# A change to a kernel

A Trainium2 kernel in raw Bass for eight cores. Each change is traced through the code before it is run; then its result is given, and at the end why.

## The inputs

From the reference program:

~~~python
D_MODEL = 1024
BATCH = 8
SEQ = 2048
DEPTH = 2
DEC_BATCH = 128
DEC_SEQ = 4
PAST_LEN = 16384
PAGE_SIZE = 128
HEAD_DIM = 64
W_A = 3 * D_MODEL // 8
W_B = 3 * D_MODEL // 8
W_C = D_MODEL // 4
A_HEADS = W_A // HEAD_DIM
B_HEADS = W_B // HEAD_DIM
C_HEADS = W_C // HEAD_DIM
MIX_WIDTH = W_A + W_B + W_C
A_KERNEL = 31
B_KERNEL = 3
CHUNK = 128
EPS = 1e-6
SPLIT_SIZES = (W_A, W_A, W_A, W_B, W_B, W_B, W_B, W_C, W_C, W_C)
IN_WIDTH = sum(SPLIT_SIZES)
kernel_name = "hybrid_conformer_shortconv_chunkmlp_step"
def setup_inputs(seed: int = 0) -> dict:
    key = jax.random.key(seed)
    ks = jax.random.split(key, 20)
    f32 = jnp.float32
    nrm = lambda k, s: jax.random.normal(k, s, f32)
    return {
        "x_prompt": nrm(ks[0], (BATCH, SEQ, D_MODEL)),
        "x_sample": nrm(ks[1], (DEC_BATCH, DEC_SEQ, D_MODEL)),
        "state_a_conv": 0.5 * nrm(ks[2], (DEPTH, DEC_BATCH, A_KERNEL - 1, W_A)),
        "state_b_conv": 0.5 * nrm(ks[3], (DEPTH, DEC_BATCH, B_KERNEL - 1, W_B)),
        "norm_g": 1.0 + 0.05 * nrm(ks[4], (DEPTH, D_MODEL)),
        "w_in": nrm(ks[5], (DEPTH, D_MODEL, IN_WIDTH)) * D_MODEL ** -0.5,
        "a_conv_w": nrm(ks[6], (DEPTH, A_KERNEL, W_A)) * A_KERNEL ** -0.5,
        "a_conv_b": 0.02 * nrm(ks[7], (DEPTH, W_A)),
        "a_ln_g": 1.0 + 0.05 * nrm(ks[8], (DEPTH, W_A)),
        "a_ln_b": 0.02 * nrm(ks[9], (DEPTH, W_A)),
        "b_conv_w": nrm(ks[10], (DEPTH, B_KERNEL, W_B)) * B_KERNEL ** -0.5,
        "c_ln_g": 1.0 + 0.05 * nrm(ks[11], (DEPTH, W_C)),
        "c_ln_b": 0.02 * nrm(ks[12], (DEPTH, W_C)),
        "c_ws": nrm(ks[13], (DEPTH, C_HEADS, CHUNK, CHUNK)) * CHUNK ** -0.5,
        "c_bs": 1.0 + 0.1 * nrm(ks[14], (DEPTH, C_HEADS, CHUNK)),
        "w_out": nrm(ks[15], (DEPTH, MIX_WIDTH, D_MODEL)) * MIX_WIDTH ** -0.5,
        "final_g": 1.0 + 0.05 * nrm(ks[16], (D_MODEL,)),
    }
~~~

## The kernel

This version passes the check below. Parts that the changes do not touch are left out, as marked.

~~~python
import numpy as np
from contextlib import ExitStack
import concourse.bass as bass
import concourse.mybir as mybir
from concourse.bass_utils import run_bass_kernel_spmd
F32 = mybir.dt.float32
BF16 = mybir.dt.bfloat16
AF = mybir.ActivationFunctionType
ALU = mybir.AluOpType
NCORES = 8
D = 1024
INW = 3456
NCT = INW // 128
WA = 384
WC = 256
DEPTH = 2
SEQ = 2048
NSEG = 16
DSEQ = 4
NS = NSEG * DSEQ
KA = 31
KB = 3
NB = 512
NBLK = SEQ // NB
NT = NB // 128
EPS = 1e-6
CT_AV, CT_AG, CT_AZ = 0, 3, 6
CT_BH, CT_BB, CT_BC, CT_BZ = 9, 12, 15, 18
CT_CU, CT_CV, CT_CZ = 21, 23, 25
GROUPS = [(CT_AV, 3), (CT_AG, 3), (CT_CV, 2), (CT_BH, 3), (CT_BC, 3), (CT_BB, 3), (CT_BZ, 3), (CT_CU, 2),
          (CT_CZ, 2), (CT_AZ, 3)]
STAGED = GROUPS[:5]
AW = NB + 32
SW = 36
SFLAT = NSEG * SW
A4W = SFLAT
SBLK = (2, 1)
PH = (False, True)
HX = (KA - 1) // 2
EW = AW // 2
class Op:
    __slots__ = ("eng", "fn", "deps", "multi", "dma", "idx", "sig", "prewait")
    def __init__(self, eng, fn, multi, dma, idx):
        self.eng, self.fn, self.multi, self.dma, self.idx = eng, fn, multi, dma, idx
        self.deps = set()
        self.sig = None
        self.prewait = None
class Sched:
    COMPUTE = ("pe", "act", "dve", "pool")
    MAXV = 4000
    NDMA = {"sp": 40, "pool": 24, "act": 8}
    def __init__(self):
        self.ops = []
        self.lastw = {}
        self.rd = {}
    def add(self, eng, fn, reads=(), writes=(), multi=False, dma=False):
        op = Op(eng, fn, multi, dma, len(self.ops))
        psr = [k for k in reads if isinstance(k, tuple) and k[0] == "psb"]
        if psr:
            reads = [k for k in reads if not (isinstance(k, tuple) and k[0] == "psb")]
            writes = list(writes) + psr
        for k in reads:
            w = self.lastw.get(k)
            if w is not None:
                op.deps.add(w)
        for k in writes:
            w = self.lastw.get(k)
            if w is not None:
                op.deps.add(w)
            op.deps.update(self.rd.get(k, ()))
        for k in reads:
            self.rd.setdefault(k, []).append(op.idx)
        for k in writes:
            self.lastw[k] = op.idx
            self.rd[k] = []
        op.deps.discard(op.idx)
        self.ops.append(op)
        return op
    def emit(self, nc, stack, block):
# ... lines 80 to 101 left out
        def getsem(name):
            if name not in sems:
                sems[name] = stack.enter_context(nc.semaphore(name))
            return sems[name]
# ... lines 106 to 166 left out
def build_program():
    nc = bass.Bass("TRN2", target_bir_lowering=False)
    S = Sched()
    def din(name, shape):
        return nc.dram_tensor(name, shape, F32, kind="ExternalInput").ap()
    def dout(name, shape):
        return nc.dram_tensor(name, shape, F32, kind="ExternalOutput").ap()
# ... lines 174 to 177 left out
    st_bt = din("st_bt", [DEPTH, 128, 3 * NSEG * 2])
    gn = din("gn", [DEPTH + 1, D])
    gc = din("gc", [128, 8])
    w_in = din("w_in", [DEPTH, NCT, 128, 1024])
# ... lines 182 to 195 left out
    sa_n = dout("sa_n", [DEPTH, 128, 3 * NS])
    sb_n = dout("sb_n", [DEPTH, 128, 3 * NSEG * 2])
    sv_s = dout("sv_s", [DEPTH, NS, WC])
    w1s = nc.dram_tensor("w1s", [NCT, 128, 1024], BF16).ap()
    xs = nc.dram_tensor("xs", [SEQ, D], F32).ap()
    hs = nc.dram_tensor("hs", [SEQ + NS, D], BF16).ap()
    ad4 = nc.dram_tensor("ad4", [2, 32, 12, AW], BF16).ap()
    ad4s = nc.dram_tensor("ad4s", [32, 12, SFLAT], BF16).ap()
    adx = nc.dram_tensor("adx", [2, 3, 2, 128, EW], BF16).ap()
    ads = nc.dram_tensor("ads", [3, 2, 128, SFLAT // 2], BF16).ap()
    cbd = nc.dram_tensor("cbd", [2, 3, 2, 128, NB // 2], F32).ap()
    csd = nc.dram_tensor("csd", [3, 2, 128, NS // 2], F32).ap()
    lns = nc.dram_tensor("lns", [2, 2, NT, 128], F32).ap()
    stack = ExitStack()
    with stack:
        def sb(name, shape, dt=F32):
            return stack.enter_context(nc.sbuf_tensor(name, shape, dt))
# ... lines 213 to 216 left out
        h_tm = sb("h_tm", [128, NH, D], BF16)
        h_fm = [sb("h_fm%d" % i, [128, 8, NB], BF16) for i in range(2)]
        h_fs = sb("h_fs", [128, 8, NS], BF16)
        mix = sb("mix", [128, 8, NB], BF16)
        mix_s = sb("mix_s", [128, 8, NS], BF16)
        A4 = sb("A4", [128, 12, A4W], BF16)
        A4f = A4[:].rearrange("p g t -> p (g t)")
        A4p = A4f[:, 0:12 * AW].rearrange("p (g t) -> p g t", t=AW)
        A8 = A4f[:, 0:24 * EW].rearrange("p (g t) -> p g t", t=EW)
        A8s = A4f.rearrange("p (g t) -> p g t", g=24)
        W4 = sb("W4", [128, 12, 8, 32], BF16)
        W8 = W4[:].rearrange("p b m c -> p (b m c)").rearrange("p (g s c) -> p g s c", g=24, s=4)
        a_ext = sb("a_ext", [128, 3, AW], BF16)
        aph = a_ext[:].rearrange("p c (f x) -> p c f x", f=2)
        a_s = sb("a_s", [128, 3 * SFLAT], BF16)
        asph = a_s[:].rearrange("p (f n) -> p f n", f=2)
        z_ext = sb("z_ext", [128, 3, NB + 2], BF16)
        z_s = sb("z_s", [128, 3 * NSEG * 6], BF16)
        t1 = sb("t1", [128, N1, NB])
        bb = sb("bb", [128, 3, NB])
        tC = sb("tC", [128, 2, NB])
        cb = sb("cb", [128, 3, NB])
        cbh = sb("cbh", [128, 3, NB], BF16)
        sq = sb("sq", [128, 3, NB], BF16)
        mvb = sb("mvb", [128, 2, NB])
        lnr = sb("lnr", [128, 2, 128])
        vn_bf = sb("vn_bf", [128, NT, WC], BF16)
        g_a = sb("g_a", [128, D])
        g_b = sb("g_b", [128, D])
        id_bf = sb("id_bf", [128, 128], BF16)
# ... lines 247 to 282 left out
        NBANK = 8
        pb = [stack.enter_context(nc.psum_tensor("pb%d" % i, [128, 512], F32)) for i in range(NBANK)]
        ring = {"bank": 0, "x": 0, "h": 0, "t": 0, "c": 0}
        span = {"bank": NBANK}
        SB = NBANK - 1
        def turn(name, n):
            v = ring[name]
            ring[name] = (v + 1) % n
            return v
        def bank():
            v = ring["bank"] % span["bank"]
            ring["bank"] = v + 1
            return v
        def pk(b):
            return ("psb", b)
        def act(out, in_, fn, reads, writes, **kw):
            S.add("act", lambda e: e.activation(out=out, in_=in_, func=fn, **kw), reads=reads, writes=writes)
        def tt(out, a, b, op, reads, writes, eng="dve"):
            S.add(eng, lambda e: e.tensor_tensor(out=out, in0=a, in1=b, op=op), reads=reads, writes=writes)
        def ts(out, a, s1, s2, op0, op1, reads, writes, eng="dve"):
            if op1 is None:
                S.add(eng, lambda e: e.tensor_scalar(out, a, s1, None, op0), reads=reads, writes=writes)
            else:
                S.add(eng, lambda e: e.tensor_scalar(out, a, s1, s2, op0, op1), reads=reads, writes=writes)
        def stt(out, a, s, b, op0, op1, reads, writes):
            S.add("dve", lambda e: e.scalar_tensor_tensor(out=out, in0=a, scalar=s, in1=b, op0=op0, op1=op1),
                  reads=reads, writes=writes)
        def dma(q, out, in_, reads, writes):
            S.add(q, lambda e: e.dma_start(out=out, in_=in_), reads=reads, writes=writes, dma=True)
        def mm(out, lhsT, rhs, start, stop, reads, writes, **kw):
            S.add("pe", lambda e: e.matmul(out, lhsT, rhs, start=start, stop=stop, **kw), reads=reads, writes=writes)
        def v4(ap):
            return ap.rearrange("p (g i) -> p g i", i=DSEQ)
        def load_win(l, c0, n):
            staged = l == 1 and (c0, n) in STAGED
            src = (w1s if staged else w_in[l])[c0:c0 + n].rearrange("c p e -> p c e")
            dma("pool", w_in_sb[:, c0:c0 + n].rearrange("p c k e -> p c (k e)"), src,
                [("w1s", c) for c in range(c0, c0 + n)] if staged else [], [("win", c) for c in range(c0, c0 + n)])
        def load_wout(l, hf, after=()):
            dma("pool", w_out_sb[:, :, hf * 512:(hf + 1) * 512], w_out[l][:, :, hf * 512:(hf + 1) * 512], list(after),
                [("wout", hf)])
        def prestage(i, after):
            c0, n = STAGED[i]
            dma("pool", w1s[c0:c0 + n].rearrange("c p e -> p c e"), w_in[1, c0:c0 + n].rearrange("c p e -> p c e"),
                after, [("w1s", c) for c in range(c0, c0 + n)])
        def x_load(src, rows, q, reads=()):
            i = turn("x", NX)
            dma(q, xr[0:rows, i, :], src, list(reads), [("xr", i)])
            return i
# ... lines 332 to 342 left out
        def h_scale(i, rows, c, g, gk):
            ht = turn("h", NH)
            stt(h_tm[0:rows, ht, :], xr[0:rows, i, :], rs[0:rows, c:c + 1], g[0:rows, :], ALU.mult, ALU.mult,
                [("xr", i), ("rs", c), gk], [("htm", ht)])
            return ht
        def h_first(i, rows):
            return h_scale(i, rows, rms(i, rows), g_a, "g_a")
        def h_turn(ht, rows=128):
            bk = bank()
            view = pb[bk][:].bitcast(BF16).rearrange("p (k t) -> p k t", t=128)
            for k in range(8):
                S.add("pe", lambda e, k=k: e.transpose(view[:, k, 0:rows], h_tm[0:rows, ht, k * 128:(k + 1) * 128],
                                                       id_bf[0:rows, 0:rows]),
                      reads=[("htm", ht), "id_bf"], writes=[pk(bk)])
            return bk, view
        def h_out(turned, par, j, split):
            bk, view = turned
            dst = h_fm[par][:, :, j * 128:(j + 1) * 128]
            if not split:
                act(dst, view, AF.Copy, [pk(bk)], [("hfm", par, j), ("hfm", par, j, 1)])
                return
            act(dst[:, 0:4], view[:, 0:4], AF.Copy, [pk(bk)], [("hfm", par, j)])
            S.add("dve", lambda e: e.tensor_copy(dst[:, 4:8], view[:, 4:8]), reads=[pk(bk)], writes=[("hfm", par, j, 1)])
        def h_load(b):
            S.add("sp", lambda e: e.dma_start_transpose(out=h_fm[b % 2][:, :, :], in_=hs[b * NB:(b + 1) * NB, :]),
                  reads=[("hs", b * NT + j) for j in range(NT)], writes=hkeys(b), dma=True)
        def h_load_s():
            S.add("sp", lambda e: e.dma_start_transpose(out=h_fs[:, :, :], in_=hs[SEQ:SEQ + NS, :]),
                  reads=[("hs", 16)], writes=["hfs"], dma=True)
        def hkeys(b):
            return [("hfm", b % 2, j) for j in range(NT)] + [("hfm", b % 2, j, 1) for j in range(NT)]
        def proj(ct, b):
            bk = bank()
            for k in range(8):
                mm(pb[bk][:, :], w_in_sb[:, ct, k, :], h_fm[b % 2][:, k, :], k == 0, k == 7,
                   [("win", ct)] + hkeys(b), [pk(bk)])
            return bk
        def proj_s(ct, bk, off):
            for k in range(8):
                mm(pb[bk][:, off:off + NS], w_in_sb[:, ct, k, :], h_fs[:, k, :], k == 0, k == 7,
                   [("win", ct), "hfs"], [pk(bk)])
        def fill_a4(b):
            d = ad4[b % 2]
            for q in range(4):
                dma("sp", d.rearrange("k (c q) t -> q k c t", q=4)[q], a_ext[32 * q:32 * q + 32, :, :],
                    [("aext", c) for c in range(3)], [("ad4", b % 2, q)])
            n = 12 * AW - 3
            for j in range(4):
                dma("sp", A4f[32 * j:32 * j + 32, 0:n], d.rearrange("k g t -> k (g t)")[:, j:j + n],
                    [("ad4", b % 2, q) for q in range(4)], [("a4", q, j) for q in range(4)])
        def fq(ap):
            return ap.rearrange("p (q f) -> p f q", f=2)
        def store_a8(c, b):
            dma("sp", adx[b % 2, c].rearrange("f p x -> p f x"), aph[:, c], [("aext", c)], [("adx", b % 2, c)])
        def load_a8(src, w, keys):
            n = 8 * w - 3
            for f in range(2):
                sv = src[:, f].rearrange("c (k g) x -> k c (g x)", g=8)
                for i in range(4):
                    dst = A4f[64 * f + 16 * i:64 * f + 16 * i + 16, 0:24 * w].rearrange("p (c n) -> p c n", c=3)
                    dma("sp", dst[:, :, 0:n], sv[:, :, i:i + n], keys(f), [("a8", f, i)])
        def fill_a8(b):
            load_a8(adx[b % 2], EW, lambda f: [("adx", b % 2, c) for c in range(3)])
        def fill_a8_s():
            for f in range(2):
                dma("sp", ads[:, f].rearrange("c p n -> p c n"), asph[:, f].rearrange("p (c n) -> p c n", c=3),
                    ["as"], [("ads", f)])
            load_a8(ads, SFLAT // 2, lambda f: [("ads", f)])
        def copy_a4(i):
            q, j = divmod(i, 4)
            av = A4p.rearrange("p (c q) t -> p c q t", q=4)
            n = NB + 28
            dst, src = av[32 * j:32 * j + 32, :, q, 0:n], a_ext[32 * q:32 * q + 32, :, j:j + n]
            keys = [("aext", c) for c in range(3)]
            if i % 3:
                act(dst, src, AF.Copy, keys, [("a4", q, j)])
            else:
                S.add("dve", lambda e: e.tensor_copy(dst, src), reads=keys, writes=[("a4", q, j)])
        def fill_a4_s():
            for q in range(4):
                dma("sp", ad4s.rearrange("k (c q) t -> q k c t", q=4)[q],
                    a_s[32 * q:32 * q + 32, :].rearrange("p (c t) -> p c t", c=3), ["as"], [("ad4s", q)])
            n = 12 * SFLAT - 3
            for j in range(4):
                dma("sp", A4f[32 * j:32 * j + 32, 0:n], ad4s.rearrange("k g t -> k (g t)")[:, j:j + n],
                    [("ad4s", q) for q in range(4)], [("a4", q, j) for q in range(4)])
        def glu(c, l, bv, bg):
            t = turn("t", N1)
            act(t1[:, t, :], pb[bg][:, :], AF.Tanh, [pk(bg)], [("t1", t)], scale=0.5)
            if PH[l]:
                stt(aph[:, c, :, HX:HX + NB // 2], fq(t1[:, t, :]), 1.0, fq(pb[bv][:, :]), ALU.add, ALU.mult,
                    [("t1", t), pk(bv)], [("aext", c)])
                return t
            stt(a_ext[:, c, KA - 1:KA - 1 + NB], t1[:, t, :], 1.0, pb[bv][:, :], ALU.add, ALU.mult,
                [("t1", t), pk(bv)], [("aext", c)])
            return t
        def avg(l, b, smp, hook):
            sbk = SB
            for c in range(3):
                bv = proj(CT_AV + c, b)
                if smp:
                    proj_s(CT_AV + c, sbk, c * NS)
                bg = proj(CT_AG + c, b)
                if smp:
                    proj_s(CT_AG + c, sbk, 192 + c * NS)
                t = glu(c, l, bv, bg)
                if PH[l]:
                    store_a8(c, b)
                if b == NBLK - 1:
                    stt(a32p[:, c, :], t1[:, t, NB - KA + 1:NB], 1.0, pb[bv][:, NB - KA + 1:NB], ALU.add, ALU.mult,
                        [("t1", t), pk(bv)], ["a32p"])
                hook(c)
            if PH[l]:
                fill_a8(b)
            else:
                fill_a4(b)
            if b == NBLK - 1:
                ts(a32p[:], a32p[:], 0.5, None, ALU.mult, None, ["a32p"], ["a32p"])
                dma("sp", sa_p[l], a32p[:].rearrange("p c k -> p (c k)"), ["a32p"], [("sa_p", l)])
            if smp:
                act(th_s[:], pb[sbk][:, 192:384], AF.Tanh, [pk(sbk)], ["th_s"], scale=0.5)
                if PH[l]:
                    for f in range(2):
                        stt(asph[:, f].rearrange("p (g x) -> p g x", x=SW // 2)[:, :, HX:HX + 2], v4(th_s[:])[:, :, f::2], 1.0,
                            v4(pb[sbk][:, 0:192])[:, :, f::2], ALU.add, ALU.mult, ["th_s", pk(sbk)], ["as"])
                else:
                    asg = a_s[:].rearrange("p (g r) -> p g r", r=SW)[:, :, KA - 1:KA - 1 + DSEQ]
                    stt(asg, v4(th_s[:]), 1.0, v4(pb[sbk][:, 0:192]), ALU.add, ALU.mult, ["th_s", pk(sbk)], ["as"])
                stt(cb_s[:], th_s[:], 1.0, pb[sbk][:, 0:192], ALU.add, ALU.mult, ["th_s", pk(sbk)], ["cb_s"])
                ts(cb_s[:], cb_s[:], 0.5, None, ALU.mult, None, ["cb_s"], ["cb_s"])
                dma("sp", sa_n[l], cb_s[:], ["cb_s"], [("sa_n", l)])
        def cv(l, b, smp):
            bks = [bank(), bank()]
            wv = [w_in_sb[:, CT_CV:CT_CV + 2, k, :] for k in range(8)]
            wk = [("win", CT_CV), ("win", CT_CV + 1)]
            for j in range(NT):
                bk, off = bks[j // 2], (j % 2) * WC
# ... lines 480 to 484 left out
                S.add("dve", lambda e, bk=bk, off=off, j=j: e.bn_stats(st6[:, j, :], pb[bk][:, off:off + WC]),
                      reads=[pk(bk)], writes=[("st6", j)])
                S.add("dve", lambda e, j=j: e.bn_aggr(mv[:, j, :], st6[:, j, :]), reads=[("st6", j)], writes=["mv"])
            ts(rsc[:], mv[:, :, 1], 1.0, EPS, ALU.mult, ALU.add, ["mv"], ["rsc"], eng="pool")
            tt(rsc[:], rsc[:], nhalf[:, 0:NT], ALU.pow, ["rsc", "nhalf"], ["rsc"], eng="pool")
            if smp:
                sbk = bank()
                for k in range(8):
                    mm(pb[sbk][0:NS, 0:WC].rearrange("p (a e) -> p a e", a=2), h_fs[:, k, :], wv[k], k == 0, k == 7,
                       wk + ["hfs"], [pk(sbk)])
                S.add("dve", lambda e: e.bn_stats(st6_s[:], pb[sbk][0:NS, 0:WC]), reads=[pk(sbk)], writes=["st6_s"])
                S.add("dve", lambda e: e.bn_aggr(mv_s[:], st6_s[:]), reads=["st6_s"], writes=["mv_s"])
                ts(rsc_s[:], mv_s[:, 1:2], 1.0, EPS, ALU.mult, ALU.add, ["mv_s"], ["rsc_s"], eng="pool")
# ... lines 498 to 511 left out
                tt(ncv_s[:], ncv_s[:], tC[0:64, 0, WC:2 * WC], ALU.add, ["ncv_s", ("tC", 0)], ["ncv_s"])
                dma("sp", sv_s[l], ncv_s[:], ["ncv_s"], [("sv_s", l)])
        def bhc(l, b, smp, norm, hook):
            sbk = SB
            for c in range(3):
                bh_ = proj(CT_BH + c, b)
                if smp:
                    proj_s(CT_BH + c, sbk, c * NS)
                bc_ = proj(CT_BC + c, b)
                if smp:
                    proj_s(CT_BC + c, sbk, 192 + c * NS)
                t = turn("t", N1)
                act(t1[:, t, :], pb[bh_][:, :], AF.Copy, [pk(bh_)], [("t1", t)])
                if c == 0:
                    norm()
                else:
                    zconv(l, c - 1)
                hook(c)
                tt(z_ext[:, c, 2:2 + NB], pb[bc_][:, :], t1[:, t, :], ALU.mult, [("t1", t), pk(bc_)], [("zext", c)])
                if b == NBLK - 1:
                    tt(z32p[:, c, :], pb[bc_][:, NB - 2:NB], t1[:, t, NB - 2:NB], ALU.mult, [("t1", t), pk(bc_)], ["z32p"])
            if b == NBLK - 1:
                dma("sp", sb_p[l], z32p[:].rearrange("p c k -> p (c k)"), ["z32p"], [("sb_p", l)])
            if smp:
                act(th_s[:], pb[sbk][:, 0:192], AF.Copy, [pk(sbk)], ["th_s"])
                zg = z_s[:].rearrange("p (g r) -> p g r", r=6)[:, :, 2:6]
                tt(zg, v4(pb[sbk][:, 192:384]), v4(th_s[:]), ALU.mult, ["th_s", pk(sbk)], ["zs"])
                tt(tC_s[:, 0:96].rearrange("p (g i) -> p g i", i=2), v4(pb[sbk][:, 192:384])[:, :, 2:4], v4(th_s[:])[:, :, 2:4],
                   ALU.mult, ["th_s", pk(sbk)], ["tC_s"])
                dma("sp", sb_n[l], tC_s[:, 0:96], ["tC_s"], [("sb_n", l)])
        def zconv(l, c):
            ts(bb[:, c, :], z_ext[:, c, 0:NB], colsA[:, l, c, 3:4], None, ALU.mult, None, [("zext", c), "colsA"],
               [("bb", c)])
            for k in (1, 2):
                stt(bb[:, c, :], z_ext[:, c, k:k + NB], colsA[:, l, c, 3 + k:4 + k], bb[:, c, :], ALU.mult, ALU.add,
                    [("zext", c), "colsA", ("bb", c)], [("bb", c)])
        def zconv_end(l, smp):
            S.add("dve", lambda e: e.tensor_copy(z_ext[:, :, 0:2], z_ext[:, :, NB:NB + 2]),
                  reads=[("zext", c) for c in range(3)], writes=[("zext", c) for c in range(3)])
            if smp:
                zv = z_s[:].rearrange("p (c g r) -> p c g r", c=3, r=6)
                bv = bb_s[:].rearrange("p (c g i) -> p c g i", c=3, i=DSEQ)
# ... lines 554 to 620 left out
        def shift_a(l):
            if PH[l]:
                av = a_ext[:].rearrange("p c (f x) -> p (c f) x", f=2)
                S.add("dve", lambda e: e.tensor_copy(av[:, :, 0:HX], av[:, :, NB // 2:NB // 2 + HX]),
                      reads=[("aext", c) for c in range(3)], writes=[("aext", c) for c in range(3)])
                return
            S.add("dve", lambda e: e.tensor_copy(a_ext[:, :, 0:KA - 1], a_ext[:, :, NB:NB + KA - 1]),
                  reads=[("aext", c) for c in range(3)], writes=[("aext", c) for c in range(3)])
        def bbz(l, b, c):
            b1, b2 = proj(CT_BB + c, b), proj(CT_BZ + c, b)
            return b1, b2
        def bbz_ew(c, b1, b2):
            t = turn("t", N1)
            act(t1[:, t, :], pb[b2][:, :], AF.Silu, [pk(b2)], [("t1", t)])
            tt(bb[:, c, :], pb[b1][:, :], bb[:, c, :], ALU.mult, [pk(b1), ("bb", c)], [("bb", c)])
            tt(mix[:, 3 + c, :], bb[:, c, :], t1[:, t, :], ALU.mult, [("bb", c), ("t1", t)], [("mix", 3 + c)])
        def bbz_s():
            sbk = SB
            for c in range(3):
                proj_s(CT_BB + c, sbk, c * NS)
                proj_s(CT_BZ + c, sbk, 192 + c * NS)
            act(th_s[:], pb[sbk][:, 192:384], AF.Silu, [pk(sbk)], ["th_s"])
            tt(bb_s[:], pb[sbk][:, 0:192], bb_s[:], ALU.mult, [pk(sbk), "bb_s"], ["bb_s"])
            tt(mix_s[:, 3:6, :].rearrange("p c t -> p (c t)"), bb_s[:], th_s[:], ALU.mult, ["bb_s", "th_s"], ["mixB_s"])
        def ln_rows(bk):
            for o, src, nm in ((0, cbh, "cbh"), (128, sq, "sq")):
                for c in range(3):
                    for j in range(NT):
                        mm(pb[bk][32 * j:32 * j + 32, o:o + 128], ones_bf[:, 0:32], src[:, c, j * 128:(j + 1) * 128],
                           c == 0, c == 2, ["ones_bf", (nm, c)], [pk(bk)], tile_position=(0, 32 * j))
# ... lines 651 to 658 left out
        def ln_mean(psm, psq, mean, var, bk, km, kv):
            act(mean, psm, AF.Copy, [pk(bk)], [km], scale=1.0 / WA)
            tt(var, mean, mean, ALU.mult, [km], [kv])
            stt(var, psq, 1.0 / WA, var, ALU.mult, ALU.subtract, [pk(bk), kv], [kv])
        def ln_rstd(var, kv):
            act(var, var, AF.Sqrt, [kv, "eps"], [kv], bias=eps_col[:, :], scale=1.0)
            S.add("dve", lambda e: e.reciprocal(var, var), reads=[kv], writes=[kv])
        def ln_spread(l, b):
            if PH[l]:
                dst = lns[b % 2].rearrange("a j t -> a (j t)").rearrange("a (f j t) -> f j a t", f=2, j=4)
                for f in range(2):
                    dma("sp", dst[f], lnr[16 * f:128:32, :, 0:64], ["lnm", "lnv"], [("lns", b % 2, f)])
            else:
                src = lnr[0:128:32]
                dma("sp", lns[b % 2].rearrange("a j t -> j a t"), src, ["lnm", "lnv"], [("lns", b % 2, f) for f in range(2)])
            dma("sp", mvb[:].rearrange("p a t -> p (a t)"), bass.AP(lns.tensor, (b % 2) * 2 * NB, [[0, 128], [1, 2 * NB]]),
                [("lns", b % 2, f) for f in range(2)], ["mvb"])
        def ln_apply(l, c):
            tt(cb[:, c, :], cb[:, c, :], mvb[:, 0, :], ALU.subtract, [("cb", c), "mvb"], [("cb", c)])
            tt(cb[:, c, :], cb[:, c, :], mvb[:, 1, :], ALU.mult, [("cb", c), "mvb"], [("cb", c)])
            act(cb[:, c, :], cb[:, c, :], AF.Silu, [("cb", c), "colsA"], [("cb", c)], bias=colsA[:, l, c, 2:3],
                scale=colsA[:, l, c, 1:2])
        def cuz(l, b, hc):
            b0 = bank()
            for j in range(NT):
                for hh in range(2):
                    h = 2 * hc + hh
                    mm(pb[b0][64 * hh:64 * hh + 64, j * 128:(j + 1) * 128], vn_bf[:, j, h * 64:(h + 1) * 64], wmT[:, h, :],
                       True, True, [("vn", j), "wmT"], [pk(b0)])
            b1, b2 = proj(CT_CU + hc, b), proj(CT_CZ + hc, b)
            tv = tC[:, hc, :].rearrange("p (j t) -> p j t", t=128)
            stt(tv, pb[b0][:, :].rearrange("p (j t) -> p j t", t=128), colsC[:, l, hc, 0:1],
                cbias[:, l, hc, :].unsqueeze(1).broadcast_to([128, NT, 128]), ALU.mult, ALU.add,
                [pk(b0), "colsC", ("cbias", l)], [("tC", hc)])
            tt(tC[:, hc, :], pb[b1][:, :], tC[:, hc, :], ALU.mult, [pk(b1), ("tC", hc)], [("tC", hc)])
            t = turn("t", N1)
            act(t1[:, t, :], pb[b2][:, :], AF.Silu, [pk(b2)], [("t1", t)])
            tt(mix[:, 6 + hc, :], tC[:, hc, :], t1[:, t, :], ALU.mult, [("tC", hc), ("t1", t)], [("mix", 6 + hc)])
        def cuz_s(l):
            sbk = SB
            for h in range(4):
                hc, hh = h // 2, h % 2
                mm(pb[sbk][64 * hh:64 * hh + 64, hc * NS:(hc + 1) * NS], vn_s[:, h * 64:(h + 1) * 64], wblk[:, h, :],
                   True, True, ["vn_s", "wblk"], [pk(sbk)])
            for hc in range(2):
                proj_s(CT_CU + hc, sbk, 128 + hc * NS)
                proj_s(CT_CZ + hc, sbk, 256 + hc * NS)
            for hc in range(2):
                stt(v4(tC_s[:, hc * NS:(hc + 1) * NS]), v4(pb[sbk][:, hc * NS:(hc + 1) * NS]), colsC[:, l, hc, 0:1],
                    cbias[:, l, hc, 0:DSEQ].unsqueeze(1).broadcast_to([128, NSEG, DSEQ]), ALU.mult, ALU.add,
                    [pk(sbk), "colsC", ("cbias", l)], ["tC_s"])
            tt(tC_s[:], pb[sbk][:, 128:256], tC_s[:], ALU.mult, [pk(sbk), "tC_s"], ["tC_s"])
            act(th_s[:, 0:128], pb[sbk][:, 256:384], AF.Silu, [pk(sbk)], ["th_s"])
            tt(mix_s[:, 6:8, :].rearrange("p c t -> p (c t)"), tC_s[:], th_s[:, 0:128], ALU.mult, ["tC_s", "th_s"],
               ["mixC_s"])
        def az(b, c):
            return proj(CT_AZ + c, b)
        def az_ew(l, c, bk):
# ... lines 717 to 723 left out
        def az_s():
            sbk = SB
            for c in range(3):
                proj_s(CT_AZ + c, sbk, c * NS)
            act(th_s[:], pb[sbk][:, 0:192], AF.Silu, [pk(sbk)], ["th_s"])
# ... lines 729 to 756 left out
        KORD = [3, 4, 5, 6, 7, 0, 1, 2]
        def o_mm(bk, hf, rows, lhs, keys, ks, start, stop):
            for k in ks:
                mm(pb[bk][0:rows, :], lhs(k), w_out_sb[:, k, hf * 512:(hf + 1) * 512], start and k == ks[0],
                   stop and k == ks[-1], keys(k) + [("wout", hf)], [pk(bk)])
        def o_add(bk, hf, rows, i):
            sl = slice(hf * 512, (hf + 1) * 512)
            tt(xr[0:rows, i, sl], pb[bk][0:rows, :], xr[0:rows, i, sl], ALU.add, [pk(bk), ("xr", i)], [("xr", i)])
        def o_tile(i, rows, lhs, keys):
            for hf in range(2):
                bk = bank()
                o_mm(bk, hf, rows, lhs, keys, KORD, True, True)
                o_add(bk, hf, rows, i)
# ... lines 770 to 783 left out
        def o_load(l, slot):
            if l == 0:
                return x_load(x_p[slot * 128:slot * 128 + 128, :], 128, "pool")
            return x_load(xs[slot * 128:slot * 128 + 128, :], 128, "pool", [("xs", slot)])
        def mix_p(j):
            return (lambda k: mix[:, k, j * 128:(j + 1) * 128]), (lambda k: [("mix", k)])
        def mix_smp():
            return (lambda k: mix_s[:, k, :]), (lambda k: ["mixB_s" if 3 <= k < 6 else ("mixC_s" if k >= 6 else "mixA_s")])
        def o_stage(l, b, ox, hooks, smp):
            done = None
            for j in range(NT):
                o_tile(ox[j], 128, *mix_p(j))
                fin = o_norm(l, b * NT + j, ox[j], 128)
                if j in hooks:
                    hooks[j]()
                if done:
                    done()
                done = fin
            if smp:
                o_tile(NX, NS, *mix_smp())
                done()
                done = o_norm(l, 16, NX, NS)
            done()
        def o_tail(l, b, ox):
            bks = [[bank(), bank()] for _ in range(2)]
            for ks, first, fin in ((KORD[0:5], True, False), (KORD[5:8], False, True)):
# ... lines 810 to 852 left out
        def build_w8(l, c, eng="dve"):
            S.add(eng, lambda e: e.tensor_tensor(
                out=W8[:, 8 * c:8 * c + 8].rearrange("p g s (k f) -> p (g s) k f", f=2),
                in0=id16[:].unsqueeze(1).unsqueeze(3).broadcast_to([128, 32, 16, 2]),
                in1=wcol[:, 64 * c:64 * c + 64].rearrange("p (n f) -> p n f", f=2).unsqueeze(2).broadcast_to([128, 32, 16, 2]),
                op=ALU.mult),
                reads=["wcol", "id16"], writes=[("w4", c)])
        def build_masks():
            tt(id16[:], id32[:, 0:16], id32[:, 16:32], ALU.add, ["id32"], ["id16"], eng="pool")
            tt(pm2[:, 0:8], id16[:, 0:8], id16[:, 8:16], ALU.add, ["id16"], ["pm2"], eng="pool")
            tt(pm2[:, 8:12], pm2[:, 0:4], pm2[:, 4:8], ALU.add, ["pm2"], ["pm2"], eng="pool")
            tt(pm2[:, 12:14], pm2[:, 8:10], pm2[:, 10:12], ALU.add, ["pm2"], ["pm2"], eng="pool")
            for dst, n, key in ((pm, 16, "pm"), (pms, 128, "pms")):
                ts(dst[:], pm2[:, 12:14].unsqueeze(2).broadcast_to([128, 2, n]), 2.0, None, ALU.mult, None, ["pm2"], [key],
                   eng="pool")
        def build_w(l, c, eng="dve"):
            if PH[l]:
                build_w8(l, c, eng)
            else:
                build_w4(l, c, eng)
        def load_wcol(l):
            if PH[l]:
                dma("sp", wcol[:], wc8[l], [], ["wcol"])
            else:
                dma("sp", wcol[:, 0:96], wc4[l], [], ["wcol"])
        def build_w4(l, c, eng="dve"):
            S.add(eng, lambda e: e.tensor_tensor(
                out=W4[:, 4 * c:4 * c + 4].rearrange("p b m c -> p (b m) c"),
                in0=id32[:].unsqueeze(1).broadcast_to([128, 32, 32]),
                in1=wcol[:, 32 * c:32 * c + 32].unsqueeze(2).broadcast_to([128, 32, 32]), op=ALU.mult),
                reads=["wcol", "id32"], writes=[("w4", c)])
        def load_mix(l):
            dma("sp", tC[:, 0, :], wst[l], [], [("tC", 0)])
            dma("sp", tC[0:64, 1, 0:256], wss[l], [], [("tC", 1)])
        def build_mix(l):
            tt(wmT[:], tC[:, 0, :].rearrange("p (h t) -> p h t", h=4), maskT[:].unsqueeze(1).broadcast_to([128, 4, 128]),
               ALU.mult, [("tC", 0), "maskT"], ["wmT"])
            tt(wblk[:], tC[0:64, 1, 0:256].rearrange("p (h t) -> p h t", h=4),
               maskT[0:64, 0:64].unsqueeze(1).broadcast_to([64, 4, 64]), ALU.mult, [("tC", 1), "maskT"], ["wblk"])
        def build_cbias(l):
            bk = bank()
            mm(pb[bk][:, :], ones_bf[:], wmT[:].rearrange("p h t -> p (h t)"), True, True, ["ones_bf", "wmT"], [pk(bk)])
            for h in range(4):
                hc, p0 = h // 2, 64 * (h % 2)
                stt(cbias[p0:p0 + 64, l, hc, :], pb[bk][p0:p0 + 64, h * 128:(h + 1) * 128], colsC[p0:p0 + 64, l, hc, 1:2],
                    cbias[p0:p0 + 64, l, hc, :], ALU.mult, ALU.add, [pk(bk), "colsC", ("cbias", l)], [("cbias", l)])
        def load_hist(l):
            cbk = [("cb", c) for c in range(3)]
            dma("sp", cb[:].rearrange("p c t -> p (c t)")[:, 0:3 * 480], st_at[l].rearrange("p c k -> p (c k)"), [], cbk)
            dma("sp", bb_s[:, 0:96], st_bt[l], [], ["bb_s"])
            dma("sp", tC[0:64, 0, :], bass.AP(cgb.tensor, l * 2 * WC, [[0, 64], [1, 2 * WC]]),
                [], [("tC", 0)])
            dma("sp", sa_o[l], st_a[l, :, DSEQ:KA - 1, :], [], [("sa_o", l)])
        def put_hist(l):
# ... lines 907 to 914 left out
            S.add("dve", lambda e: e.tensor_copy(z_s[:].rearrange("p (g r) -> p g r", r=6)[:, :, 0:2],
                                                 bb_s[:, 0:96].rearrange("p (g r) -> p g r", r=2)),
                  reads=["bb_s"], writes=["zs"])
        def g_row(dst, i, key):
            dma("sp", dst[:], bass.AP(gn.tensor, i * D, [[0, 128], [1, D]]), [], [key])
        for t_, v_, k_ in ((nhalf, -0.5, ["nhalf"]), (eps_col, EPS, ["eps"]), (id_bf, 0.0, ["id_bf"]),
# ... lines 921 to 935 left out
        def h_zero(j):
            ht = turn("h", NH)
            i, c = hx[j], cs[j]
            ts(h_tm[:, ht, :], xr[:, i, :], rs[:, c:c + 1], None, ALU.mult, None, [("xr", i), ("rs", c)], [("htm", ht)])
            bk, view = h_turn(ht)
            return bk, view
        def h_zero_out(j, turned):
            bk, view = turned
            tt(h_fm[0][:, :, j * 128:(j + 1) * 128], view, gcol[:].unsqueeze(2).broadcast_to([128, 8, 128]), ALU.mult,
               [pk(bk), "gcol"], [("hfm", 0, j), ("hfm", 0, j, 1)])
        def half(ct, bk, hf):
            for k in range(8):
                mm(pb[bk][:, hf * 256:(hf + 1) * 256], w_in_sb[:, ct, k, :], h_fm[0][:, k, hf * 256:(hf + 1) * 256],
                   k == 0, k == 7, [("win", ct), ("hfm", 0, 2 * hf), ("hfm", 0, 2 * hf + 1)], [pk(bk)])
        def first_avg():
            gb = {}
            def halves(c, hf):
                if hf == 0:
                    gb[c] = (bank(), bank())
                half(CT_AV + c, gb[c][0], hf)
                half(CT_AG + c, gb[c][1], hf)
# ... lines 957 to 966 left out
            glu(0, 0, *gb[0])
            if PH[0]:
                store_a8(0, 0)
            halves(1, 1)
            glu(1, 0, *gb[1])
            if PH[0]:
                store_a8(1, 0)
            halves(2, 0)
            halves(2, 1)
            glu(2, 0, *gb[2])
            if PH[0]:
                store_a8(2, 0)
                fill_a8(0)
        first_avg()
        load_win(0, CT_CV, 2)
        dma("sp", colsA[:].rearrange("p l c k -> p l (c k)"), cols.rearrange("l p k -> p l k"), [], ["colsA"])
        dma("sp", colsC[:].rearrange("p l c k -> p l (c k)"), colsc.rearrange("l p k -> p l k"), [], ["colsC"])
        load_wcol(0)
        dma("sp", cbias[:].rearrange("p l c k -> p l (c k)"), cbs_d.rearrange("l p k -> p l k"), [("hfm", 0, 3)],
            [("cbias", 0), ("cbias", 1)])
        load_mix(0)
        g_row(g_a, 0, "g_a")
        for a in range(4):
            S.add("pool", lambda e, a=a: e.affine_select(out=id32[:], in_=id32[:], pattern=[[-1, 32]],
                                                         compare_op=ALU.not_equal, fill=0.5, base=-32 * a,
                                                         channel_multiplier=1), reads=["id32"], writes=["id32"])
        build_masks()
        S.add("pool", lambda e: e.affine_select(out=maskT[:], in_=maskT[:], pattern=[[1, 128]], compare_op=ALU.is_ge,
                                                fill=0.0, base=0, channel_multiplier=-1), reads=["maskT"], writes=["maskT"])
        for c0, n in GROUPS[3:7]:
            load_win(0, c0, n)
        def x_tile(slot):
            return x_load(x_p[slot * 128:(slot + 1) * 128, :], 128, "pool")
        hx = [x_tile(NT + j) for j in range(NT)]
        for c0, n in GROUPS[7:]:
            load_win(0, c0, n)
        seq = [(l, b) for l in range(DEPTH) for b in range(NBLK)]
        pre = iter(range(len(STAGED)))
        a4i = iter(range(16))
        for idx, (l, b) in enumerate(seq):
            prev = seq[idx - 1] if idx else None
            nxt = seq[idx + 1] if idx + 1 < len(seq) else None
            smp = b == SBLK[l]
            pend = b == SBLK[l] + 1
            swap = l == 0 and b == NBLK - 1
            own_h = idx and nxt and nxt[0] == 0
            ox = []
            hts = []
            span["bank"] = NBANK - 1 if smp else NBANK
            def o_next():
                if prev:
                    ox.append(o_load(prev[0], prev[1] * NT + len(ox)))
            def chain(j, when):
                if when:
                    hts.append(h_first(hx[j], 128))
            def turn_out(j, when):
                if when:
                    h_out(h_turn(hts[j]), nxt[1] % 2, j, idx == 0)
            def avg_hook(c):
                chain(c, own_h)
                o_next()
                if c == 2:
                    turn_out(0, own_h)
# ... lines 1030 to 1055 left out
            def copies(n):
                if start and not PH[0]:
                    for _ in range(n):
                        copy_a4(next(a4i))
            copies(2)
            def bhc_hook(c):
                turn_out(c + 2, own_h and c < 2)
                copies(3)
# ... lines 1064 to 1069 left out
            if b == 0:
                build_cbias(l)
            def z_last():
                zconv(l, 2)
                zconv_end(l, smp)
            def conv_now():
                if PH[l]:
                    conv_ph(l, b)
                else:
                    conv(l)
                shift_a(l)
                if smp:
                    if PH[l]:
                        fill_a8_s()
                    else:
                        fill_a4_s()
                if b == NBLK - 1 and nxt:
                    S.add("dve", lambda e: e.memset(a_ext[:], 0.0), writes=[("aext", c) for c in range(3)])
            def rows():
                sbank = bank()
                n = 64 if PH[l] else 128
                if PH[l]:
                    ln_rows_ph(sbank)
                else:
                    ln_rows(sbank)
                ln_mean(pb[sbank][:, 0:n], pb[sbank][:, n:2 * n], lnr[:, 0, 0:n], lnr[:, 1, 0:n], sbank, "lnm", "lnv")
                ln_rstd(lnr[:, 1, 0:n], "lnv")
                ln_spread(l, b)
            if prev:
                o_stage(prev[0], prev[1], ox, {0: z_last, 1: conv_now, 2: rows}, pend)
            else:
                z_last()
            if b == NBLK - 1 and nxt:
                S.add("dve", lambda e: e.memset(z_ext[:, :, 0:2], 0.0), writes=[("zext", c) for c in range(3)])
            if prev and prev[0] != l:
                load_wout(1, 0)
                load_wout(1, 1)
            if l == 0 and idx and b + 2 < NBLK:
                hx = [x_tile((b + 2) * NT + j) for j in range(NT)]
            if l == 0 and b in (1, 2):
                for _ in range(3 if b == 1 else 2):
                    prestage(next(pre), ["mvb"])
            pbs = bbz(l, b, 0)
            bbz_ew(0, *pbs)
            copies(3)
            lead_s = l == 0 and b == SBLK[0] - 1
            if lead_s:
                hts.append(h_first(NX, NS))
            pbs = bbz(l, b, 1)
            bbz_ew(1, *pbs)
            copies(2)
            chain(0, start)
            if swap:
                build_w(1, 0, "pool")
            pbs = bbz(l, b, 2)
            bbz_ew(2, *pbs)
            chain(1, start)
            if lead_s:
                bk, view = h_turn(hts[-1], NS)
                act(h_fs[:], view[:, :, 0:NS], AF.Copy, [pk(bk)], ["hfs"])
            if not prev:
                conv_now()
            if smp:
                bbz_s()
            if swap:
                load_win(1, CT_BB, 3)
                load_win(1, CT_BZ, 3)
            cuz(l, b, 0)
            if not prev:
                rows()
            turn_out(0, start)
            chain(2, start)
            if swap:
                build_w(1, 1, "pool")
            if idx:
                ln_apply(l, 0)
            cuz(l, b, 1)
            turn_out(1, start)
            chain(3, start)
            if smp:
                cuz_s(l)
            if swap:
                load_win(1, CT_CU, 2)
                load_win(1, CT_CZ, 2)
                load_mix(1)
                build_w(1, 2, "pool")
            if idx:
                ln_apply(l, 1)
            zb = [az(b, 0), az(b, 1)]
            turn_out(2, start)
            zb.append(az(b, 2))
            if swap:
                load_win(1, CT_AZ, 3)
            turn_out(3, start)
            if start:
                hx = [x_tile(2 * NT + j) for j in range(NT)]
                load_wout(0, 0)
                load_wout(0, 1)
                g_row(g_b, 1, "g_b")
                ln_apply(l, 0)
                ln_apply(l, 1)
            ln_apply(l, 2)
            for c in range(3):
                az_ew(l, c, zb[c])
            if smp:
                az_s()
                if PH[l]:
                    conv_s_ph(l)
                else:
                    conv_s(l)
            if b == SBLK[l] - 1:
                load_hist(l)
            if l == 0 and b == NBLK - 1:
                g_row(g_a, 2, "g_a")
        ox = [o_load(1, (NBLK - 1) * NT + j) for j in range(NT)]
        o_tail(1, NBLK - 1, ox)
        with nc.Block() as block:
            S.emit(nc, stack, block)
    return nc
_CACHE = {}
def _get_program():
    if "nc" not in _CACHE:
        _CACHE["nc"] = build_program()
    return _CACHE["nc"]
def kernel(x_prompt, x_sample, state_a_conv, state_b_conv, norm_g, w_in, a_conv_w, a_conv_b, a_ln_g, a_ln_b,
# ... lines 1195 to 1198 left out
    def perm(a):
        a = f(a).copy()
        for l in range(DEPTH):
            if PH[l]:
                r = a[l].reshape(-1, 3, 16, 2, 4)
                a[l] = r.transpose(0, 1, 3, 4, 2).reshape(a[l].shape)
        return a
    def col3(a):
        return f(a).reshape(DEPTH, -1, 3, 128).transpose(0, 3, 2, 1)
# ... lines 1208 to 1212 left out
    az = slice(2 * WA, 3 * WA)
# ... lines 1214 to 1264 left out
    R = res.results
    def chan(a, n):
        return a.reshape(DEPTH, 128, 3, n).transpose(0, 3, 2, 1).reshape(DEPTH, n, WA)
# ... lines 1268 to 1279 left out
~~~

## The check

Each version is built for the chip and then run in the instruction-level simulator with its race detector on. The run must end, and the outputs must be finite and agree with the reference within bounds. A version can fail by a data race, a semaphore race, a deadlock, NaN or inf, wrong values, a read of memory that it has not written, or a refusal by the build. The simulator fills memory that was never written with NaN and refuses most reads of bytes that still belong to an earlier tile. The race detector takes semaphore waits and drains, with what follows from them, as order. Queue order serves between TensorE's matmuls and transposes, except in the row-tile case below; on another engine it does not order a compute instruction's write after an earlier compute instruction's read, whatever the distance. It also counts as data races, when nothing orders them, two engines on one PSUM bank and 32-partition quadrant, reads included; two matmuls from different row tiles of one tiling mode into one bank and quadrant; and two Pool instructions in which different Q7 cores both read or both write the same 16 partitions, the cores being counted from each operand's start partition. A wait on an engine's compute instruction covers its earlier compute instructions. Most reads of SBUF or PSUM bytes last written under another tensor's name are refused, padding included.

## Change 1, to the kernel above

~~~diff
--- before.py
+++ after.py
@@ -199,8 +199,6 @@
     w1s = nc.dram_tensor("w1s", [NCT, 128, 1024], BF16).ap()
     xs = nc.dram_tensor("xs", [SEQ, D], F32).ap()
     hs = nc.dram_tensor("hs", [SEQ + NS, D], BF16).ap()
-    ad4 = nc.dram_tensor("ad4", [2, 32, 12, AW], BF16).ap()
-    ad4s = nc.dram_tensor("ad4s", [32, 12, SFLAT], BF16).ap()
     adx = nc.dram_tensor("adx", [2, 3, 2, 128, EW], BF16).ap()
     ads = nc.dram_tensor("ads", [3, 2, 128, SFLAT // 2], BF16).ap()
     cbd = nc.dram_tensor("cbd", [2, 3, 2, 128, NB // 2], F32).ap()
@@ -221,7 +219,7 @@
         mix_s = sb("mix_s", [128, 8, NS], BF16)
         A4 = sb("A4", [128, 12, A4W], BF16)
         A4f = A4[:].rearrange("p g t -> p (g t)")
-        A4p = A4f[:, 0:12 * AW].rearrange("p (g t) -> p g t", t=AW)
+        A4p = A4[:]
         A8 = A4f[:, 0:24 * EW].rearrange("p (g t) -> p g t", t=EW)
         A8s = A4f.rearrange("p (g t) -> p g t", g=24)
         W4 = sb("W4", [128, 12, 8, 32], BF16)
@@ -381,15 +379,13 @@
             for k in range(8):
                 mm(pb[bk][:, off:off + NS], w_in_sb[:, ct, k, :], h_fs[:, k, :], k == 0, k == 7,
                    [("win", ct), "hfs"], [pk(bk)])
-        def fill_a4(b):
-            d = ad4[b % 2]
+        def fill_a4():
+            av = A4p.rearrange("p (c q) t -> p c q t", q=4)
+            n = NB + 28
             for q in range(4):
-                dma("sp", d.rearrange("k (c q) t -> q k c t", q=4)[q], a_ext[32 * q:32 * q + 32, :, :],
-                    [("aext", c) for c in range(3)], [("ad4", b % 2, q)])
-            n = 12 * AW - 3
-            for j in range(4):
-                dma("sp", A4f[32 * j:32 * j + 32, 0:n], d.rearrange("k g t -> k (g t)")[:, j:j + n],
-                    [("ad4", b % 2, q) for q in range(4)], [("a4", q, j) for q in range(4)])
+                for j in range(4):
+                    dma("sp", av[32 * j:32 * j + 32, :, q, 0:n], a_ext[32 * q:32 * q + 32, :, j:j + n],
+                        [("aext", c) for c in range(3)], [("a4", q, j)])
         def fq(ap):
             return ap.rearrange("p (q f) -> p f q", f=2)
         def store_a8(c, b):
@@ -419,13 +415,13 @@
             else:
                 S.add("dve", lambda e: e.tensor_copy(dst, src), reads=keys, writes=[("a4", q, j)])
         def fill_a4_s():
+            av = A4[:].rearrange("p (c q) t -> p c q t", q=4)
+            asv = a_s[:].rearrange("p (c t) -> p c t", c=3)
+            n = SFLAT - 3
             for q in range(4):
-                dma("sp", ad4s.rearrange("k (c q) t -> q k c t", q=4)[q],
-                    a_s[32 * q:32 * q + 32, :].rearrange("p (c t) -> p c t", c=3), ["as"], [("ad4s", q)])
-            n = 12 * SFLAT - 3
-            for j in range(4):
-                dma("sp", A4f[32 * j:32 * j + 32, 0:n], ad4s.rearrange("k g t -> k (g t)")[:, j:j + n],
-                    [("ad4s", q) for q in range(4)], [("a4", q, j) for q in range(4)])
+                for j in range(4):
+                    dma("sp", av[32 * j:32 * j + 32, :, q, 0:n], asv[32 * q:32 * q + 32, :, j:j + n],
+                        ["as"], [("a4", q, j)])
         def glu(c, l, bv, bg):
             t = turn("t", N1)
             act(t1[:, t, :], pb[bg][:, :], AF.Tanh, [pk(bg)], [("t1", t)], scale=0.5)
@@ -455,7 +451,7 @@
             if PH[l]:
                 fill_a8(b)
             else:
-                fill_a4(b)
+                fill_a4()
             if b == NBLK - 1:
                 ts(a32p[:], a32p[:], 0.5, None, ALU.mult, None, ["a32p"], ["a32p"])
                 dma("sp", sa_p[l], a32p[:].rearrange("p c k -> p (c k)"), ["a32p"], [("sa_p", l)])
@@ -488,7 +484,7 @@
             ts(rsc[:], mv[:, :, 1], 1.0, EPS, ALU.mult, ALU.add, ["mv"], ["rsc"], eng="pool")
             tt(rsc[:], rsc[:], nhalf[:, 0:NT], ALU.pow, ["rsc", "nhalf"], ["rsc"], eng="pool")
             if smp:
-                sbk = bank()
+                sbk = SB
                 for k in range(8):
                     mm(pb[sbk][0:NS, 0:WC].rearrange("p (a e) -> p a e", a=2), h_fs[:, k, :], wv[k], k == 0, k == 7,
                        wk + ["hfs"], [pk(sbk)])
@@ -515,11 +511,7 @@
             sbk = SB
             for c in range(3):
                 bh_ = proj(CT_BH + c, b)
-                if smp:
-                    proj_s(CT_BH + c, sbk, c * NS)
                 bc_ = proj(CT_BC + c, b)
-                if smp:
-                    proj_s(CT_BC + c, sbk, 192 + c * NS)
                 t = turn("t", N1)
                 act(t1[:, t, :], pb[bh_][:, :], AF.Copy, [pk(bh_)], [("t1", t)])
                 if c == 0:
@@ -533,6 +525,9 @@
             if b == NBLK - 1:
                 dma("sp", sb_p[l], z32p[:].rearrange("p c k -> p (c k)"), ["z32p"], [("sb_p", l)])
             if smp:
+                for c in range(3):
+                    proj_s(CT_BH + c, sbk, c * NS)
+                    proj_s(CT_BC + c, sbk, 192 + c * NS)
                 act(th_s[:], pb[sbk][:, 0:192], AF.Copy, [pk(sbk)], ["th_s"])
                 zg = z_s[:].rearrange("p (g r) -> p g r", r=6)[:, :, 2:6]
                 tt(zg, v4(pb[sbk][:, 192:384]), v4(th_s[:]), ALU.mult, ["th_s", pk(sbk)], ["zs"])
@@ -985,7 +980,6 @@
         dma("sp", cbias[:].rearrange("p l c k -> p l (c k)"), cbs_d.rearrange("l p k -> p l k"), [("hfm", 0, 3)],
             [("cbias", 0), ("cbias", 1)])
         load_mix(0)
-        g_row(g_a, 0, "g_a")
         for a in range(4):
             S.add("pool", lambda e, a=a: e.affine_select(out=id32[:], in_=id32[:], pattern=[[-1, 32]],
                                                          compare_op=ALU.not_equal, fill=0.5, base=-32 * a,
@@ -993,13 +987,14 @@
         build_masks()
         S.add("pool", lambda e: e.affine_select(out=maskT[:], in_=maskT[:], pattern=[[1, 128]], compare_op=ALU.is_ge,
                                                 fill=0.0, base=0, channel_multiplier=-1), reads=["maskT"], writes=["maskT"])
-        for c0, n in GROUPS[3:7]:
+        for c0, n in GROUPS[3:]:
             load_win(0, c0, n)
         def x_tile(slot):
             return x_load(x_p[slot * 128:(slot + 1) * 128, :], 128, "pool")
         hx = [x_tile(NT + j) for j in range(NT)]
-        for c0, n in GROUPS[7:]:
-            load_win(0, c0, n)
+        load_wout(0, 0)
+        load_wout(0, 1)
+        dma("sp", g_a[:], bass.AP(gn.tensor, 0, [[0, 128], [1, D]]), [("win", CT_BZ)], ["g_a"])
         seq = [(l, b) for l in range(DEPTH) for b in range(NBLK)]
         pre = iter(range(len(STAGED)))
         a4i = iter(range(16))
@@ -1096,7 +1091,7 @@
                 ln_rstd(lnr[:, 1, 0:n], "lnv")
                 ln_spread(l, b)
             if prev:
-                o_stage(prev[0], prev[1], ox, {0: z_last, 1: conv_now, 2: rows}, pend)
+                o_stage(prev[0], prev[1], ox, {0: z_last, 2: conv_now, 3: rows} if PH[l] else {0: z_last, 1: conv_now, 2: rows}, pend)
             else:
                 z_last()
             if b == NBLK - 1 and nxt:
@@ -1106,24 +1101,23 @@
                 load_wout(1, 1)
             if l == 0 and idx and b + 2 < NBLK:
                 hx = [x_tile((b + 2) * NT + j) for j in range(NT)]
-            if l == 0 and b in (1, 2):
-                for _ in range(3 if b == 1 else 2):
-                    prestage(next(pre), ["mvb"])
             pbs = bbz(l, b, 0)
             bbz_ew(0, *pbs)
             copies(3)
             lead_s = l == 0 and b == SBLK[0] - 1
             if lead_s:
                 hts.append(h_first(NX, NS))
+            if l == 0 and b in (1, 2):
+                for _ in range(3 if b == 1 else 2):
+                    prestage(next(pre), ["mvb"])
             pbs = bbz(l, b, 1)
             bbz_ew(1, *pbs)
             copies(2)
-            chain(0, start)
             if swap:
                 build_w(1, 0, "pool")
             pbs = bbz(l, b, 2)
             bbz_ew(2, *pbs)
-            chain(1, start)
+            chain(0, start)
             if lead_s:
                 bk, view = h_turn(hts[-1], NS)
                 act(h_fs[:], view[:, :, 0:NS], AF.Copy, [pk(bk)], ["hfs"])
@@ -1137,15 +1131,14 @@
             cuz(l, b, 0)
             if not prev:
                 rows()
-            turn_out(0, start)
-            chain(2, start)
+            chain(1, start)
             if swap:
                 build_w(1, 1, "pool")
             if idx:
                 ln_apply(l, 0)
             cuz(l, b, 1)
-            turn_out(1, start)
-            chain(3, start)
+            turn_out(0, start)
+            chain(2, start)
             if smp:
                 cuz_s(l)
             if swap:
@@ -1155,7 +1148,10 @@
                 build_w(1, 2, "pool")
             if idx:
                 ln_apply(l, 1)
-            zb = [az(b, 0), az(b, 1)]
+            zb = [az(b, 0)]
+            turn_out(1, start)
+            chain(3, start)
+            zb.append(az(b, 1))
             turn_out(2, start)
             zb.append(az(b, 2))
             if swap:
@@ -1163,8 +1159,6 @@
             turn_out(3, start)
             if start:
                 hx = [x_tile(2 * NT + j) for j in range(NT)]
-                load_wout(0, 0)
-                load_wout(0, 1)
                 g_row(g_b, 1, "g_b")
                 ln_apply(l, 0)
                 ln_apply(l, 1)
~~~

### Trace

1. Hunks in order.
 - `ad4` and `ad4s` (DRAM) are deleted.
 - `A4p` becomes `A4[:]`, so its group pitch goes from AW = 544 to A4W = 576.
 - `fill_a4` becomes 16 SBUF-to-SBUF DMAs, `a_ext` to A4. `fill_a4_s` does the same from `a_s`. The call drops its argument.
 - In `cv` the sample bank is SB (7), not `bank()`.
 - In `bhc` the sample projections into SB move after the loop.
 - The `g_a` load moves later and gains a read of `("win", CT_BZ)`. `GROUPS[3:]` load in one run, then `hx`, then `load_wout(0, *)`.
 - With PH[l], the hooks become 0, 2, 3.
 - `prestage` moves after `bbz_ew(0)`.
 - In the start block the `chain` calls and `turn_out` 0 and 1 slide later, and `turn_out` 1 and `chain` 3 fall between az 0 and az 1.

2. Bounds of `fill_a4`. n = 512 + 28 = 540. The source `a_ext[32q:32q+32, :, j:j+n]` ends at column 540 for j=0 and 543 for j=3, inside 544. The destination view is `p c q t` with t = 576, columns 0..539. Partitions come from dim 0 on both sides and the last dim is contiguous, as the Trainium skill's DMA rules demand. Both sides are bf16, so there is no cast on SP. Odd j starts at a 2-byte multiple, which is legal.

3. Are the source bytes written? `glu` writes 30..541, and the shift or a memset supplies 0..29. Column 542 is read at j=3. The initial fill is in left-out lines, but `copy_a4` already reads `j:j+n` to 542 in block 0, and the old fill read all 544 columns. The moved read therefore touches nothing beyond what was read before.

4. Does a reader meet the unwritten tail 540..575 of a group? W4 has 8 shifts m of 4 taps each, so a window starts at 4m ≤ 28 and ends at 28 + 511 = 539, the last written column. `conv` itself is left out. The printed users of the prompt layout, `copy_a4` and `fill_a4`, both take the 576 pitch through `A4p`, so they agree with each other.

5. Sample fill: n = 573, and source columns j..j+572 end at 575 for j=3, inside SFLAT = 16*36 = 576. A segment needs offsets up to 28+3 = 31, so segment 15 needs 540+31 = 571 < 573. The old code filled 573..575 of groups 0..10 from the next group; the new one leaves them. Window arithmetic never arrives there. `conv_s` is left out. The columns 34 and 35 of each segment of `a_s` were also read by the deleted DMAs.

6. Layer 1 reuses A4 as A8. Could it now see holes that the flat fills of layer 0 covered? `load_a8` writes 8w-3 columns per c: for w = 272, group 7 gets x = 0..268, and four windows need 12+255 = 267. For w = 288, group 7 gets 0..284, and the last segment needs 270+12+1 = 283. Each stays within what layer 1 writes itself.

7. Ordering of A4. The keys are `("a4", q, j)`, all 16, each written by exactly one DMA. Previously each j DMA wrote four q keys. A reader that listed only some q could now wait for too little; the key lists of `conv` and `conv_s` are left out. But block 0 already fills by single (q, j) copies on ACT and DVE, so for `conv` a partial list could already have been exposed. Write after read: the next fill waits for recorded readers of the same key.

8. "a4" and "a8" are different keys over one memory. For (1,0), `load_a8` waits for `adx`, which waits for `glu`, which waits for a projection issued on PE after layer 0's last `conv`. A wait on that PE instruction covers earlier ones, and that conv waited for the fill DMAs. The order comes by this chain, and the direct DMAs do not lengthen it past conv. `shift_a` writes aext and so waits for the 16 DMA readers.

9. Does SB in `cv` get overwritten before use? At (0,2) and (1,1), span is 7, so `bank()` gives 0..6 and never 7. Sequence: avg's sample groups in 7, read by `th_s`, `as` and `cb_s`; then cv's group in 7, read by bn_stats and the sample normalisation. In the old `bhc`, `proj_s(CT_BH + 0, sbk, 0)` came before `norm()` and would have destroyed it. Now the projections stand after the loop, and `norm()` runs at c == 0 inside it. That closes the overwrite as far as printed. The bodies of `cv_norm` and `late_s` are left out. Reads of "psb" keys become writes, so PE, ACT and DVE on bank 7 are serialised, with no bank conflict.

10. Accumulation in bank 7: `k == 0` clears the bank's bits over the written quadrants, but every group of 8 matmuls ends before the next starts. Finished data stays, since only bits are cleared. BH fills 0..191 and BC 192..383; readers come after all six groups. `h_fs` is still intact there: its next writer is issued later or is key-ordered.

11. `g_a`: the new read of `("win", 18)` finds its writer in the `GROUPS[3:]` loop above it. Between the old and new places only masks, weights and x tiles are issued; the first printed use of `g_a` is `h_first` in the main loop. SP waits for a Pool DMA issued earlier with no dependence on a later SP DMA, so no cycle forms. `load_wout(0)` has no earlier reader of its tensor.

12. Start block: old order was chain 0, chain 1, turn 0, chain 2, turn 1, chain 3, turn 2, turn 3. New order: the same. Slots of `h_tm`, `rs` and `xr` rotate identically. Banks: az0, turn1, az1, turn2, az2, turn3 take 6 successive banks of 8 before `az_ew`, so zb[0] is not reused. `hx` is replaced only after chain 3.

13. Hooks in layer 1: j runs 0..3, so 2 and 3 both fire, conv before rows. One `o_tile`/`o_norm` stands between them, as with 1 and 2, so any scratch shared with `sq` meets the same interleaving. `fill_a8_s` still precedes `conv_s_ph`, and `ln_apply` comes after `o_stage`. Every rows() call precedes it.

14. `prestage`: b=1 takes three, b=2 takes two, total 5 = len(STAGED). `after` is `mvb`, whose writer is still the same `ln_spread`. The staged loads of layer 1 follow by the `w1s` key.

15. DMA counts: a prompt fill uses 16 SP DMAs rather than 8, on 40 slots. `emit` is left out; slot reuse rests on `prewait`, which cannot be checked here. Per-DMA size is 32 partitions by 3 runs, far below the descriptor limit.

16. Weighing: no printed line yields a fault. The riskiest new access is cv's sample result in bank 7 across the start of `bhc`; it is closed by the `proj_s` pair now standing under `if smp:` after the loop with `norm()` inside. Next comes the 576 pitch, closed by last needed column 539 against n = 540. The forecast is a pass, with residual doubt on left-out key lists.

Verdict before the run: it passes the check (chance of passing: 88 in 100).

### Result

The version passed the check.

## Why change 1 passed

A near version failed with a data race:

~~~text
RaceCondition: Single-core race (core 0)
WRITE(A4) without proper synchronization with prior op READ(A4) which is PE instruction #1343, but this WRITE is only synchronized with PE instructions through #1342. The current op is SDMA packets on HWDGE queue of SP (qSPDynamicHW) engines 0,1,2,3,4,5,6,7,8,9,10,11,12,13,14,15 (#66 on engine 0).
Prior Instruction I-3741 :  PE Matmult out=[dt.float32@pb4_set+16384:[[512, 32], [1, 512]]] in=[dt.bfloat16@A4_set+4924:[[6912, 128], [1, 512]], dt.bfloat16@W4_set+2528:[[3072, 128], [1, 32]]] start_tensor_calc=False stop_tensor_calc=True tile_size=(128, 32) tile_position=(0, 32)  update:S[c_pe_0]++1
[cut]
~~~

From that version to this one:

~~~diff
--- before.py
+++ after.py
@@ -220,5 +220,5 @@
         A4 = sb("A4", [128, 12, A4W], BF16)
         A4f = A4[:].rearrange("p g t -> p (g t)")
-        A4p = A4f[:, 0:12 * AW].rearrange("p (g t) -> p g t", t=AW)
+        A4p = A4[:]
         A8 = A4f[:, 0:24 * EW].rearrange("p (g t) -> p g t", t=EW)
         A8s = A4f.rearrange("p (g t) -> p g t", g=24)
~~~

The easiest place to break was the A4 layout, because `fill_a4` and `fill_a4_s` share the keys `("a4", q, j)` and each direct DMA now writes one q. One key orders the two fills only if q names the same bytes in both. `A4p = A4[:]` ensures that: both use pitch 576. Group 8 of the sample fill ends at 8·576 + 572 = 5180, below group 9 at 5184.

The near version kept pitch 544 for the prompt. Its message names a PE read at A4 element 4924 = 9·544 + 28, with W4 element 2528 = 9·256 + 7·32: group 9 (c=2, q=1), m=7, elements 4924..5435. The message does not name the DMA. Likely it is a q=0 DMA of `fill_a4_s`, whose group 8 covers 4608..5180, the only write under another q that overlaps. It waits for q=0 readers, so PE #1342 is covered and #1343 is not.

The passing kernel before the change also used 544 against 576, but each DMA into A4 in its `fill_a4` and `fill_a4_s` wrote `[("a4", q, j) for q in range(4)]` and so waited for readers of every q. The deciding rule comes from `Sched.add`: it orders by key, not by address. The message confirms the missing wait.

On a chip. No chip run of this version is shown, and a pass in the simulator leaves that open.

The trace in hindsight. The right forecast missed the main risk. Step 7 came nearest ("each j DMA wrote four q keys"), but never asked whether q means the same bytes in both fills. Step 4 compared only `copy_a4` with `fill_a4`, and step 16 closed the pitch by "539 against n = 540", a bound that also holds at pitch 544.

Step 5 is false in "filled 573..575 of groups 0..10 from the next group": the flat copy takes position t from t+j, so all three come from the next group only for j=3, and none for j=0.

Steps 3, 4, 5, 7, 9 and 15 rested partly on left-out lines (initial fills, `conv`, `conv_s`, `cv_norm`, `late_s`, `emit`). The pass settles those doubts for the simulator only.

To carry over. When a fill that claimed every dependency key is split into DMAs claiming one key each, check that every layout sharing those keys maps each key to the same bytes, pitch included.
